# Ordering of the Pool engine's zero fill of the MoE output buffer and of its row gathers through DRAM

A Trainium2 kernel in raw Bass, reviewed for correctness before it was run.

## The reference

~~~python
import jax, jax.numpy as jnp
from jax import lax
import numpy as np
D_MODEL = 1024
BATCH = 1
SEQ = 256
DEPTH = 2
HEAD_DIM = 64
ROPE_THETA = 10000.0
NORM_EPS = 1e-6
GMLP_GROUPS = 4
GMLP_WIDTH = GMLP_GROUPS * HEAD_DIM
GMLP_CHUNK = 128
DIL_CONFIGS = ((128, 1), (512, 4), (2048, 16))
DIL_HEADS_PER_GROUP = 4
DIL_HEADS = DIL_HEADS_PER_GROUP * len(DIL_CONFIGS)
DIL_WIDTH = DIL_HEADS * HEAD_DIM
DIL_OUT_WIDTH = DIL_HEADS_PER_GROUP * HEAD_DIM
EVEN_IN = 2 * GMLP_WIDTH + 3 * DIL_WIDTH
EVEN_OUT = GMLP_WIDTH + DIL_OUT_WIDTH
MOBA_HEADS = 12
MOBA_WIDTH = MOBA_HEADS * HEAD_DIM
MOBA_BLOCK = 256
MOBA_TOPK = 3
MOBA_Q_CHUNK = 16
CONV_WIDTH = 256
CONV_TAPS = 3
ODD_IN = 3 * MOBA_WIDTH + 3 * CONV_WIDTH
ODD_OUT = MOBA_WIDTH + CONV_WIDTH
D_FF = 2816
N_EXPERTS = 8
TOP_K = 2
D_FF_EXPERT = 3584
N_EVEN = (DEPTH + 1) // 2
N_ODD = DEPTH // 2
kernel_name = "hybrid_gmlp_dilated_moba_shortconv_moe"
def rms_norm(x, g):
    xf = x.astype(jnp.float32)
    y = xf * lax.rsqrt(jnp.mean(xf * xf, axis=-1, keepdims=True) + NORM_EPS)
    return (y * g.astype(jnp.float32)).astype(x.dtype)
def rope_tables(seq):
    inv = 1.0 / (ROPE_THETA ** (jnp.arange(0, HEAD_DIM, 2, dtype=jnp.float32) / HEAD_DIM))
    ang = jnp.arange(seq, dtype=jnp.float32)[:, None] * inv[None, :]
    ang = jnp.concatenate([ang, ang], axis=-1)
    return jnp.cos(ang)[:, None, :], jnp.sin(ang)[:, None, :]
def apply_rope(x, cos, sin):
    xf = x.astype(jnp.float32)
    half = HEAD_DIM // 2
    rot = jnp.concatenate([-xf[..., half:], xf[..., :half]], axis=-1)
    return (xf * cos + rot * sin).astype(x.dtype)
def prep_qk(q, k, gq, gk, cos, sin):
    return apply_rope(rms_norm(q, gq), cos, sin), apply_rope(rms_norm(k, gk), cos, sin)
def swiglu(h, wg, wu, wd):
    return (jax.nn.silu(h @ wg) * (h @ wu)) @ wd
def gmlp_spatial_gating(z, v_gain, ws, bs):
    b, s, _ = z.shape
    z = jax.nn.gelu(z)
    u, v = z[..., :GMLP_WIDTH], z[..., GMLP_WIDTH:]
    v = rms_norm(v.reshape(b, s, GMLP_GROUPS, HEAD_DIM), v_gain.reshape(GMLP_GROUPS, HEAD_DIM))
    v = v.reshape(b, s // GMLP_CHUNK, GMLP_CHUNK, GMLP_GROUPS, HEAD_DIM)
    causal = jnp.tril(jnp.ones((GMLP_CHUNK, GMLP_CHUNK), dtype=bool))
    w = jnp.where(causal[None], ws, jnp.zeros_like(ws))
    y = jnp.einsum('gij,bcjgd->bcigd', w, v) + jnp.swapaxes(bs, 0, 1)[:, :, None]
    return u * y.reshape(b, s, GMLP_WIDTH)
def banded_causal_attention(q, k, v, band):
    n, L, h, dh = q.shape
    nb = -(-L // band)
    pad = nb * band - L
    def blocks(t):
        return jnp.pad(t, ((0, 0), (0, pad), (0, 0), (0, 0))).reshape(n, nb, band, h, dh)
    def with_prev(t):
        prev = jnp.pad(t[:, :-1], ((0, 0), (1, 0), (0, 0), (0, 0), (0, 0)))
        return jnp.concatenate([prev, t], axis=2)
    qb, kw, vw = blocks(q), with_prev(blocks(k)), with_prev(blocks(v))
    sc = jnp.einsum('nbqhd,nbkhd->nbhqk', qb, kw, preferred_element_type=jnp.float32) * (HEAD_DIM ** -0.5)
    qi = jnp.arange(band)[:, None] + band
    kj = jnp.arange(2 * band)[None, :]
    dist = qi - kj
    blk = jnp.arange(nb)[:, None, None]
    mask = (dist >= 0) & (dist <= band) & (blk * band - band + kj >= 0)
    sc = jnp.where(mask[None, :, None], sc, -jnp.inf)
    m = jnp.max(sc, axis=-1, keepdims=True)
    p = jnp.exp(sc - m)
    l = jnp.sum(p, axis=-1, keepdims=True)
    o = jnp.einsum('nbhqk,nbkhd->nbhqd', p, vw.astype(jnp.float32)) / l
    lse = (m + jnp.log(l))[..., 0]
    o = o.transpose(0, 1, 3, 2, 4).reshape(n, nb * band, h, dh)[:, :L]
    lse = lse.transpose(0, 1, 3, 2).reshape(n, nb * band, h)[:, :L]
    return o, lse
def to_strided(t, dil):
    b, s, h, dh = t.shape
    return t.reshape(b, s // dil, dil, h, dh).transpose(0, 2, 1, 3, 4).reshape(b * dil, s // dil, h, dh)
def from_strided(t, b, dil):
    rest = t.shape[2:]
    L = t.shape[1]
    t = t.reshape((b, dil, L) + rest)
    t = jnp.moveaxis(t, 1, 2)
    return t.reshape((b, L * dil) + rest)
def dilated_attention(q, k, v):
    b = q.shape[0]
    outs, lses = [], []
    for g, (window, dil) in enumerate(DIL_CONFIGS):
        hs = slice(g * DIL_HEADS_PER_GROUP, (g + 1) * DIL_HEADS_PER_GROUP)
        o, lse = banded_causal_attention(to_strided(q[:, :, hs], dil), to_strided(k[:, :, hs], dil),
                                         to_strided(v[:, :, hs], dil), window // dil)
        outs.append(from_strided(o, b, dil))
        lses.append(from_strided(lse, b, dil))
    w = jax.nn.softmax(jnp.stack(lses, axis=0), axis=0)
    return jnp.sum(w[..., None] * jnp.stack(outs, axis=0), axis=0)
def moba_attention(q, k, v):
    b, s, h, dh = q.shape
    q, k, v = (t.transpose(0, 2, 1, 3) for t in (q, k, v))
    nblk = -(-s // MOBA_BLOCK)
    pad = nblk * MOBA_BLOCK - s
    kb = jnp.pad(k, ((0, 0), (0, 0), (0, pad), (0, 0))).reshape(b, h, nblk, MOBA_BLOCK, dh)
    vb = jnp.pad(v, ((0, 0), (0, 0), (0, pad), (0, 0))).reshape(b, h, nblk, MOBA_BLOCK, dh)
    kmean = jnp.mean(kb.astype(jnp.float32), axis=3)
    pos = jnp.arange(s)
    own = pos // MOBA_BLOCK
    gate = jnp.einsum('bhsd,bhnd->bhsn', q.astype(jnp.float32), kmean)
    fully_past = jnp.arange(nblk)[None, :] < own[:, None]
    gate = jnp.where(fully_past, gate, -jnp.inf)
    top_val, top_idx = lax.top_k(gate, min(MOBA_TOPK, nblk))
    idx = jnp.concatenate([top_idx.astype(jnp.int32),
                           jnp.broadcast_to(own[None, None, :, None], (b, h, s, 1)).astype(jnp.int32)], axis=-1)
    valid = jnp.concatenate([jnp.isfinite(top_val), jnp.ones((b, h, s, 1), dtype=bool)], axis=-1)
    nc = s // MOBA_Q_CHUNK
    def chunks(t):
        return jnp.moveaxis(t.reshape((b, h, nc, MOBA_Q_CHUNK) + t.shape[3:]), 2, 0)
    bi = jnp.arange(b)[:, None, None, None]
    hi = jnp.arange(h)[None, :, None, None]
    offs = jnp.arange(MOBA_BLOCK)
    def attend(args):
        qc, ic, vc, pc = args
        kg = kb[bi, hi, ic]
        vg = vb[bi, hi, ic]
        sc = jnp.einsum('bhqd,bhqjnd->bhqjn', qc, kg, preferred_element_type=jnp.float32) * (HEAD_DIM ** -0.5)
        kpos = ic[..., None] * MOBA_BLOCK + offs
        mask = vc[..., None] & (kpos <= pc[None, None, :, None, None])
        sc = jnp.where(mask, sc, -jnp.inf)
        shp = sc.shape
        p = jax.nn.softmax(sc.reshape(shp[:3] + (-1,)), axis=-1).reshape(shp)
        return jnp.einsum('bhqjn,bhqjnd->bhqd', p, vg.astype(jnp.float32))
    out = lax.map(attend, (chunks(q), chunks(idx), chunks(valid), pos.reshape(nc, MOBA_Q_CHUNK)))
    out = jnp.moveaxis(out, 0, 2).reshape(b, h, s, dh)
    return out.transpose(0, 2, 1, 3)
def short_conv_mixer(bg, cg, xz, w):
    z = cg * xz
    s = z.shape[1]
    zp = jnp.pad(z, ((0, 0), (CONV_TAPS - 1, 0), (0, 0)))
    y = sum(w[t] * zp[:, t:t + s] for t in range(CONV_TAPS))
    return bg * y
def moe_swiglu(h, router_w, wg, wu, wd):
    logits = jnp.einsum('bsd,de->bse', h, router_w, preferred_element_type=jnp.float32)
    top_val, top_idx = lax.top_k(logits, TOP_K)
    gates = jax.nn.softmax(top_val, axis=-1)
    gate = jnp.einsum('bske,bsk->bse', jax.nn.one_hot(top_idx, N_EXPERTS, dtype=jnp.float32), gates).astype(h.dtype)
    out = jnp.zeros_like(h)
    for e in range(N_EXPERTS):
        out = out + gate[..., e:e + 1] * swiglu(h, wg[e], wu[e], wd[e])
    return out
def setup_inputs(seed: int = 0) -> dict:
    key = jax.random.key(seed)
    ks = jax.random.split(key, 22)
    def nrm(k, shape, scale):
        return jax.random.normal(k, shape, jnp.float32) * scale
    def gain(k, shape):
        return 1.0 + 0.02 * jax.random.normal(k, shape, jnp.float32)
    ne, no = N_EVEN, N_ODD
    return {
        'x': nrm(ks[0], (BATCH, SEQ, D_MODEL), 1.0),
        'norm_mix': gain(ks[1], (DEPTH, D_MODEL)),
        'norm_ffn': gain(ks[2], (DEPTH, D_MODEL)),
        'w_in_ab': nrm(ks[3], (ne, D_MODEL, EVEN_IN), D_MODEL ** -0.5),
        'gmlp_v_gain': gain(ks[4], (ne, GMLP_WIDTH)),
        'gmlp_ws': nrm(ks[5], (ne, GMLP_GROUPS, GMLP_CHUNK, GMLP_CHUNK), GMLP_CHUNK ** -0.5),
        'gmlp_bs': 1.0 + 0.1 * jax.random.normal(ks[6], (ne, GMLP_GROUPS, GMLP_CHUNK), jnp.float32),
        'dil_q_gain': gain(ks[7], (ne, HEAD_DIM)),
        'dil_k_gain': gain(ks[8], (ne, HEAD_DIM)),
        'w_out_ab': nrm(ks[9], (ne, EVEN_OUT, D_MODEL), EVEN_OUT ** -0.5),
        'ffn_w_gate': nrm(ks[10], (ne, D_MODEL, D_FF), D_MODEL ** -0.5),
        'ffn_w_up': nrm(ks[11], (ne, D_MODEL, D_FF), D_MODEL ** -0.5),
        'ffn_w_down': nrm(ks[12], (ne, D_FF, D_MODEL), D_FF ** -0.5),
        'w_in_cd': nrm(ks[13], (no, D_MODEL, ODD_IN), D_MODEL ** -0.5),
        'moba_q_gain': gain(ks[14], (no, HEAD_DIM)),
        'moba_k_gain': gain(ks[15], (no, HEAD_DIM)),
        'conv_w': nrm(ks[16], (no, CONV_TAPS, CONV_WIDTH), CONV_TAPS ** -0.5),
        'w_out_cd': nrm(ks[17], (no, ODD_OUT, D_MODEL), ODD_OUT ** -0.5),
        'router_w': nrm(ks[18], (no, D_MODEL, N_EXPERTS), D_MODEL ** -0.5),
        'moe_w_gate': nrm(ks[19], (no, N_EXPERTS, D_MODEL, D_FF_EXPERT), D_MODEL ** -0.5),
        'moe_w_up': nrm(ks[20], (no, N_EXPERTS, D_MODEL, D_FF_EXPERT), D_MODEL ** -0.5),
        'moe_w_down': nrm(ks[21], (no, N_EXPERTS, D_FF_EXPERT, D_MODEL), D_FF_EXPERT ** -0.5),
    }
def reference(x, norm_mix, norm_ffn, w_in_ab, gmlp_v_gain, gmlp_ws, gmlp_bs, dil_q_gain, dil_k_gain,
              w_out_ab, ffn_w_gate, ffn_w_up, ffn_w_down, w_in_cd, moba_q_gain, moba_k_gain, conv_w,
              w_out_cd, router_w, moe_w_gate, moe_w_up, moe_w_down):
    b, s, _ = x.shape
    cos, sin = rope_tables(s)
    for layer in range(DEPTH):
        i = layer // 2
        h = rms_norm(x, norm_mix[layer])
        if layer % 2 == 0:
            p = h @ w_in_ab[i]
            o1 = 2 * GMLP_WIDTH
            o2 = o1 + DIL_WIDTH
            o3 = o2 + DIL_WIDTH
            a_out = gmlp_spatial_gating(p[..., :o1], gmlp_v_gain[i], gmlp_ws[i], gmlp_bs[i])
            q = p[..., o1:o2].reshape(b, s, DIL_HEADS, HEAD_DIM)
            k = p[..., o2:o3].reshape(b, s, DIL_HEADS, HEAD_DIM)
            v = p[..., o3:].reshape(b, s, DIL_HEADS, HEAD_DIM)
            q, k = prep_qk(q, k, dil_q_gain[i], dil_k_gain[i], cos, sin)
            b_out = dilated_attention(q, k, v).reshape(b, s, DIL_OUT_WIDTH).astype(h.dtype)
            x = x + jnp.concatenate([a_out, b_out], axis=-1) @ w_out_ab[i]
            x = x + swiglu(rms_norm(x, norm_ffn[layer]), ffn_w_gate[i], ffn_w_up[i], ffn_w_down[i])
        else:
            p = h @ w_in_cd[i]
            o1 = MOBA_WIDTH
            o2 = 2 * MOBA_WIDTH
            o3 = 3 * MOBA_WIDTH
            o4 = o3 + CONV_WIDTH
            o5 = o4 + CONV_WIDTH
            q = p[..., :o1].reshape(b, s, MOBA_HEADS, HEAD_DIM)
            k = p[..., o1:o2].reshape(b, s, MOBA_HEADS, HEAD_DIM)
            v = p[..., o2:o3].reshape(b, s, MOBA_HEADS, HEAD_DIM)
            q, k = prep_qk(q, k, moba_q_gain[i], moba_k_gain[i], cos, sin)
            c_out = moba_attention(q, k, v).reshape(b, s, MOBA_WIDTH).astype(h.dtype)
            d_out = short_conv_mixer(p[..., o3:o4], p[..., o4:o5], p[..., o5:], conv_w[i])
            x = x + jnp.concatenate([c_out, d_out], axis=-1) @ w_out_cd[i]
            x = x + moe_swiglu(rms_norm(x, norm_ffn[layer]), router_w[i], moe_w_gate[i], moe_w_up[i], moe_w_down[i])
    return x
_drawn_inputs = setup_inputs
def setup_inputs(seed=0):
    import zlib
    import numpy as np
    out = dict(_drawn_inputs(seed))
    spreads = {}
    factors = {'gmlp_v_gain': 3.596,
     'dil_q_gain': 3.278,
     'dil_k_gain': 4.932,
     'moba_q_gain': 8.0,
     'moba_k_gain': 8.0}
    for name, (base, spread) in spreads.items():
        noise = np.random.default_rng([zlib.crc32(name.encode()), seed]).standard_normal(out[name].shape)
        drawn = base * np.exp(spread * noise) if base else spread * noise
        out[name] = __import__('jax').numpy.asarray(drawn.astype(out[name].dtype))
    for name, factor in factors.items():
        out[name] = (out[name] * factor).astype(out[name].dtype)
    return out
~~~

## The kernel before

This version failed with a data race:

~~~text
RaceCondition: Single-core race (core 0)
WRITE(moe_y_hi_94) without proper synchronization with prior op READ(x_scaled_69) which is PE instruction #2460, but this WRITE is only synchronized with PE instructions through #2458.
Prior Instruction I-3555 :  PE Matmult out=[dt.float32@psum_set+2176:[[4096, 128], [1, 128]]] in=[dt.float32@const_53_set:[[834, 128], [1, 128]], dt.float32@x_scaled_69_set+1024:[[2048, 128], [1, 128]]] start_tensor_calc=True stop_tensor_calc=True is_transpose=True tile_size=(128, 128) tile_position=(0, 0) 
Current Instruction I-746 :  PL Memset wait:S[x_rows_stored]>=16 out=[dt.float32@moe_y_hi_94_set:[[1024, 128], [1, 1024]]] mode=Const constant=0  update:S[zeroed]++1
~~~

Parts that the change does not touch are left out, as marked.

~~~python
from contextlib import ExitStack
import numpy as np
import concourse.bass as bass
from concourse import mybir
F32 = mybir.dt.float32
F32R = mybir.dt.float32r
BF16 = mybir.dt.bfloat16
I32 = mybir.dt.int32
ACT = mybir.ActivationFunctionType
ALU = mybir.AluOpType
AX = mybir.AxisListType
P = 128
SEQ, D = 256, 1024
TT = SEQ // P
KD = D // P
HD = 64
HH = HD // 2
GW = 256
GG = 4
HEADS = 12
QW = HEADS * HD
CW = 256
FF = 2816
FE = 3584
NE = 8
EPS = 1e-6
QSCALE = HD ** -0.5
NEG = -1e30
RING = 7
TILE = 4096
UNIT = 1024
SPLITS = 4
SLAB = 512
SLABS = FE // SLAB
JOB_TILES = 3 * SLABS
JOB_UNITS = JOB_TILES * TILE // UNIT
JOBS_MAX = NE + 3
JCOLS = JOBS_MAX + 1
OUT_CD_ORDER = (6, 7, 4, 5, 0, 1, 2, 3)
C_ID, C_IOTA, C_UP, C_ONE = 0, 128, 256, 384
C_COS, C_SIN, C_LT = 512, 640, 768
C_TOK = C_LT + 64
C_COLS = C_TOK + 2
EMPTY = 1024
M_DIL0, M_DIL1, M_CAUSAL = 0, 384, 1152
M_COLS = M_CAUSAL + 256
R_MIX, R_FFN, R_BS, R_CONV = 0, 16, 32, 36
R_ROWS = R_CONV + 6
B_DQ, B_DK, B_MQ, B_MK, B_GV = 0, 64, 128, 192, 256
# ... lines 50 to 115 left out
def decoder_trunk(nc, x, norm_mix, norm_ffn, w_in_ab, gmlp_v_gain, gmlp_ws, gmlp_bs, dil_q_gain, dil_k_gain,
# ... lines 117 to 120 left out
    U_MOE, T_MOE = len(units), len(tiles)
# ... lines 122 to 125 left out
    with ExitStack() as ctx:
# ... lines 127 to 191 left out
        x_rows = nc.dram_tensor("x_rows", (SEQ, D), F32, kind="Internal").ap()
        ps = ctx.enter_context(nc.psum_tensor("psum", [P, 8, 512], F32))
        ident = cst[:, C_ID:C_ID + P]
        def sem(name):
            return ctx.enter_context(nc.semaphore(name))
# ... lines 197 to 205 left out
        xs_act, xs_dve = sem("xs_act"), sem("xs_dve")
        xt_done, xt_hi, xt_lo = sem("xt_done"), sem("xt_hi"), sem("xt_lo")
        proj_act = sem("proj_act")
        sq_ready, sq_used = sem("squares_ready"), sem("squares_used")
# ... lines 210 to 212 left out
        router_hi_ready, router_lo_ready = sem("router_hi_ready"), sem("router_lo_ready")
        masks_loaded, x_rows_stored, x_rows_gathered = sem("masks_loaded"), sem("x_rows_stored"), sem("x_rows_gathered")
        slot_row_done, slot_row_ready = sem("slot_row_done"), sem("slot_row_ready")
        qkT_done, qkT_act, qkT_dve = sem("qkT_done"), sem("qkT_act"), sem("qkT_dve")
# ... lines 217 to 226 left out
        cnt_done, meta_ready = sem("counts_done"), sem("meta_ready")
        pick_ready, gather_done, xg_hi_ready, xg_lo_ready = (
            sem("pick_ready"), sem("gather_done"), sem("xg_hi_ready"), sem("xg_lo_ready"))
        silu_ready, h_ready = sem("silu_ready"), sem("h_ready")
        hT_done, hT_hi, hT_lo = sem("hT_done"), sem("hT_hi"), sem("hT_lo")
        y_zeroed, y_act, y_dve = sem("y_zeroed"), sem("y_act"), sem("y_dve")
        last_done, last_added = sem("last_done"), sem("last_added")
        comb_done, comb_added = sem("combine_done"), sem("combine_added")
        pickT_done, pickT_ready, zeroed = sem("pickT_done"), sem("pickT_ready"), sem("zeroed")
        out_stored = sem("out_stored")
        SS, MS, SD, RS = 0, 2, 4, 6
        HSS, HMS, HSD, HRS, HN = 16, 72, 128, 184, 56
        MX, NM, LS, RL = 240, 264, 288, 312
# ... lines 240 to 243 left out
        T_TMP, T_POS, T_OVER, T_OIDX, T_W, T_Q, T_JP, T_JG = 96, 112, 136, 144, 152, 176, 192, 216
        T_F, T_CMP, T_CMP2 = 240, 256, 384
        T_GTOK, T_GSLOT = 512, 514
# ... lines 247 to 265 left out
            act.activation(part(wh, u, w), raw_unit(u), ACT.Copy).then_inc(hi_ready, 1)
        def split_lo(dve, u):
            if u >= U_MOE:
                return
            w = units[u][4]
            dve.wait_ge(hi_ready, u + 1)
            dve.tensor_tensor(part(wl, u, w), raw_unit(u), part(wh, u, w).bitcast(F32),
                              ALU.subtract).then_inc(lo_ready, 1)
        def moe_raw(i, q):
            return raw[:, i % RING, q * UNIT:(q + 1) * UNIT]
        def moe_split_hi(act, j, v):
            i, q = divmod(v, TILE // UNIT)
            if q == 0:
                act.wait_ge(slot_loaded[i % RING],
                            16 * (T_MOE // RING + i // RING + 1) + j * (16 * JOB_TILES // RING))
            act.wait_ge(unit_used, j * JOB_UNITS + (U_MOE + v - SPLITS + 1))
            act.activation(wh[:, v % SPLITS, :], moe_raw(i, q), ACT.Copy).then_inc(hi_ready, 1)
        def moe_split_lo(dve, j, v):
            i, q = divmod(v, TILE // UNIT)
            dve.wait_ge(hi_ready, j * JOB_UNITS + (U_MOE + v + 1))
            dve.tensor_tensor(wl[:, v % SPLITS, :], moe_raw(i, q), wh[:, v % SPLITS, :].bitcast(F32),
                              ALU.subtract).then_inc(lo_ready, 1)
        job_steps = [("g", 0), ("u", 0)]
        for i in range(1, SLABS):
            job_steps += [("g", i), ("u", i), ("d", i - 1)]
        job_steps += [("d", SLABS - 1)]
        ROPE_HEADS = 3
        ROPE_PARTS = TT * HEADS // ROPE_HEADS
        def rope_part(eng, link, scratch, which, part_, roped):
            n = ROPE_HEADS
            w = n * HD
            t, h0 = divmod(part_ * n, HEADS)
            c0 = which * QW + h0 * HD
            v = pqk[:, t, c0:c0 + w].rearrange("p (h d) -> p h d", d=HD)
            t1 = scratch[:, 0:w].rearrange("p (h d) -> p h d", d=HD)
            t2 = scratch[:, w:2 * w].rearrange("p (h d) -> p h d", d=HD)
            cos = rope_t[:, 2 * which, t, :]
            sin = rope_t[:, 2 * which + 1, t, :]
            eng.tensor_tensor(t1, v, cos.unsqueeze(1).broadcast_to([P, n, HD]), ALU.mult)
            for a, b in ((0, HH), (HH, 0)):
                ins = eng.tensor_tensor(t2[:, :, a:a + HH], v[:, :, b:b + HH],
                                        sin[:, a:a + HH].unsqueeze(1).broadcast_to([P, n, HH]), ALU.mult)
            link(ins)
            link(eng.tensor_tensor(t1, t1, t2, ALU.add))
            rs = head_sums(HRS, which, t)[:, h0:h0 + n]
            ins = eng.tensor_tensor(v, t1, rs.unsqueeze(2).broadcast_to([P, n, HD]), ALU.mult)
            if part_ == ROPE_PARTS - 1:
                ins.then_inc(roped, 1)
            else:
                link(ins)
        heads_of = [[(n // 4, [g * 4 + n % 4 for g in range(3)]) for n in range(8)],
                    [(n // 4, [6 * (n % 4 // 2) + n % 2 + 2 * g for g in range(3)]) for n in range(8)]]
        score_banks = [(2,), (3,), (0,), (1,), (2, 3), (0, 1), (2, 3), (0, 1)]
        max_before = [0, 0, 0, 0, 2, 4, 5, 6]
        def scores_psum(n):
            b, keys = score_banks[n], P * len(score_banks[n])
            flat = ps[:, b[0]:b[0] + len(b), :].rearrange("p b f -> p (b f)")
            return flat[:, 0:4 * keys].rearrange("p (s k) -> p s k", k=keys)[:, 0:3, :]
        col_tiles = ((0, 1, 2, "g", 3, 4), (0, 1, 2, 3, 4))
        read_act = ((1, 2, 3, 4, 5, 6), (7, 8, 9, 10, 11))
        heads_order = ((0, 0), (0, 1), (1, 0), (1, 1), (0, 2), (1, 2))
        heads_banks = ((4, 5, 6, 7, 0, 1), (7, 0, 1, 2, 4, 5))
        QUARTER_BANKS = (5, 3, 4, 1)
        gain_rows = (R_MIX, R_FFN, R_MIX + KD, R_FFN + KD)
        nblk = sum(w // P for w in widths)
        block_slab = [s for s, w in enumerate(widths) for _ in range(w // P)]
        block_first = [sum(w // P for w in widths[:s]) for s in range(len(widths))]
        block = ctx.enter_context(nc.Block())
        @block.sync
        def _(sp):
            sp.dma_start(xres[:, :, :], x[0].rearrange("(t p) d -> p t d", p=P)).then_inc(x_loaded, 16)
            sp.dma_start(cst[:, :], const_f32).then_inc(const_loaded, 16)
            sp.dma_start(par_rows[R_MIX:R_MIX + 16, :], norm_mix.rearrange("l (k p) -> (l k) p", p=P)).then_inc(par_loaded, 16)
            sp.dma_start(par_rows[R_FFN:R_FFN + 16, :], norm_ffn.rearrange("l (k p) -> (l k) p", p=P)).then_inc(par_loaded, 16)
            sp.dma_start(par_rows[R_BS:R_BS + 4, :], gmlp_bs[0]).then_inc(par_loaded, 16)
            sp.dma_start(par_rows[R_CONV:R_CONV + 6, :], conv_w[0].rearrange("t (k p) -> (t k) p", p=P)).then_inc(par_loaded, 16)
            for t, (src, nrow, ncol) in enumerate(tiles):
                if t >= RING:
                    sp.wait_ge(lo_ready, tile_last[t - RING] + 1)
                dst = raw[:, t % RING, 0:nrow * ncol].rearrange("p (k f) -> p k f", f=ncol)
                if t == 0:
                    h = nrow // 2
                    sp.dma_start(dst[:, 0:h, :], src[:, 0:h, :]).then_inc(first_part_loaded, 16)
                    sp.dma_start(dst[:, h:nrow, :], src[:, h:nrow, :]).then_inc(slot_loaded[0], 16)
                else:
                    sp.dma_start(dst, src).then_inc(slot_loaded[t % RING], 16)
                if t == 0:
                    for src, at_, n in ((dil_q_gain, B_DQ, HD), (dil_k_gain, B_DK, HD), (moba_q_gain, B_MQ, HD),
                                        (moba_k_gain, B_MK, HD), (gmlp_v_gain, B_GV, GW)):
                        sp.dma_start(row_src[0:1, at_:at_ + n], src).then_inc(rows_loaded, 16)
                    sp.dma_start(ws_in[:, :, :], gmlp_ws[0].rearrange("g i j -> i g j")).then_inc(ws_loaded, 16)
                if t == RING - 1:
                    sp.dma_start(router[:, :, :], router_w[0].rearrange("(k p) e -> p k e", p=P)).then_inc(router_loaded, 16)
            def job_loads(e, j, static_first):
                for i, (kind, s) in enumerate(job_steps):
                    if static_first and i < RING:
                        sp.wait_ge(lo_ready, tile_last[T_MOE - RING + i] + 1)
                    else:
                        sp.wait_ge(lo_ready, j * JOB_UNITS + (U_MOE + (i - RING + 1) * (TILE // UNIT)))
                    if kind == "d":
                        src = moe_w_down[0, e, s * SLAB:(s + 1) * SLAB, :]
                        dst = raw[:, i % RING, :].rearrange("p (k f) -> p k f", k=4)
                    else:
                        w = moe_w_gate if kind == "g" else moe_w_up
                        src = w[0, e, :, s * SLAB:(s + 1) * SLAB]
                        dst = raw[:, i % RING, :].rearrange("p (k f) -> p k f", k=KD)
                    if len(src.shape) == 3:
                        src = src.rearrange("o (k p) f -> p (o k) f", p=P)
                    else:
                        src = src.rearrange("(k p) f -> p k f", p=P)
                    sp.dma_start(dst, src).then_inc(slot_loaded[i % RING], 16)
            job_loads(0, 0, True)
            with sp.Fori(1, NE - 1) as j:
                job_loads(bass.ds(j, 1), j, False)
            sp.wait_ge(meta_ready, 1)
            jobs = sp.value_load(meta[0:1, 0:1], min_val=NE, max_val=JOBS_MAX)
            with sp.Fori(NE - 1, jobs) as j:
                e = sp.value_load(meta[0:1, bass.ds(j - (NE - 2), 1)], min_val=0, max_val=NE - 1)
                job_loads(bass.ds(e, 1), j, False)
            sp.wait_ge(lo_ready, jobs * JOB_UNITS + (U_MOE - JOB_UNITS + (2 * RING + 1) * (TILE // UNIT)))
            sp.dma_start(raw[0:1, 0, 0:P], const_f32[0:1, 0:P]).then_inc(slot_loaded[0], 16)
            for n in range(2 * TT):
                half, t = divmod(n, TT)
                cs = slice(half * 512, half * 512 + 512)
                sp.wait_ge(last_added, n + 1)
                sp.dma_start(out[0, t * P:(t + 1) * P, cs], xres[:, t, cs]).then_inc(out_stored, 16)
            sp.wait_ge(out_stored, 16 * 2 * TT)
        @block.gpsimd
        def _(pool):
            pool.wait_ge(ws_loaded, 16)
            pool.affine_select(out=ws_in[:, :, :], in_=ws_in[:, :, :], compare_op=ALU.is_ge, fill=0.0, base=0,
                               pattern=[[0, GG], [-1, P]], channel_multiplier=1).then_inc(ws_masked, 1)
            pool.dma_start(msk[:, :], const_mask).then_inc(masks_loaded, 16)
            n = [0]
            def step(ins):
                n[0] += 1
                ins.then_inc(pool_chain, 1)
                pool.wait_ge(pool_chain, n[0])
            def rope_k(layer):
                pool.wait_ge(head_rstd, layer + 1)
                pool.wait_ge(rope_ready, layer + 1)
                for part_ in range(ROPE_PARTS):
                    rope_part(pool, step, tmp[:, 1, :], 1, part_, k_roped)
            def rope_tables(gq, gk):
                for n, g in enumerate((gq, gk)):
                    gain = rowpar[:, g:g + HD]
                    for half in range(2):
                        lo = half * HH
                        hi = HH - lo
                        last = pool.tensor_tensor(
                            rope_t[:, 2 * n + 1, :, lo:lo + HH],
                            cst[:, C_SIN:C_SIN + TT * HD].rearrange("p (t d) -> p t d", t=TT)[:, :, lo:lo + HH],
                            gain[:, hi:hi + HH].unsqueeze(1).broadcast_to([P, TT, HH]), ALU.mult)
                    last = pool.tensor_tensor(
                        rope_t[:, 2 * n, :, :],
                        cst[:, C_COS:C_COS + TT * HD].rearrange("p (t d) -> p t d", t=TT),
                        gain.unsqueeze(1).broadcast_to([P, TT, HD]), ALU.mult)
                last.then_inc(rope_ready, 1)
            pool.wait_ge(row_ready, 1)
            pool.wait_ge(const_loaded, 16)
            rope_tables(B_DQ, B_DK)
            rope_k(0)
            pool.wait_ge(gv_rstd, 1)
            v = uv[:, :, GW:2 * GW].rearrange("p t (g d) -> p t g d", g=GG)
            for t in range(TT):
                rs = small[:, HRS + t * GG:HRS + (t + 1) * GG]
                step(pool.tensor_tensor(v[:, t], v[:, t], rs.unsqueeze(2).broadcast_to([P, GG, HD]), ALU.mult))
            pool.tensor_tensor(uv[:, :, GW:2 * GW], uv[:, :, GW:2 * GW],
                               rowpar[:, B_GV:B_GV + GW].unsqueeze(1).broadcast_to([P, TT, GW]),
                               ALU.mult).then_inc(gv_ready, 1)
            pool.wait_ge(q_roped, 1)
            pool.wait_ge(k_roped, 1)
            rope_tables(B_MQ, B_MK)
            rope_k(1)
            pool.wait_ge(cv_z, 1)
            pool.wait_ge(cv_copied, 2)
            conv_s = rowpar[:, B_GV:B_GV + SEQ]
            taps = [colpar[:, R_CONV + 2 * t:R_CONV + 2 * t + 2] for t in range(3)]
            for c in range(2):
                step(pool.tensor_scalar(conv_y[:, c, :], conv_z[:, c, :], taps[2][:, c:c + 1], None, ALU.mult))
            for back in (1, 2):
                for c in range(2):
                    step(pool.tensor_scalar(conv_s[:, 0:SEQ - back], conv_z[:, c, 0:SEQ - back],
                                            taps[2 - back][:, c:c + 1], None, ALU.mult))
                    step(pool.tensor_tensor(conv_y[:, c, back:SEQ], conv_y[:, c, back:SEQ],
                                            conv_s[:, 0:SEQ - back], ALU.add))
            pool.tensor_tensor(conv_y[:, :, :], conv_y[:, :, :], conv_b[:, :, :], ALU.mult).then_inc(cv_ready, 1)
            pool.wait_ge(ct_lo, 6)
            pool.memset(rt[:, T_GSLOT:T_GSLOT + 1], 0.0)
            pool.memset(rt[:, T_JP:T_JP + TT * JCOLS], -1.0)
            pool.memset(rt[:, T_JG:T_JG + TT * JCOLS], 0.0).then_inc(zeroed, 1)
            pool.tensor_copy(count_t[:, :, :],
                             cst[:, C_UP:C_UP + 2 * P].rearrange("p (n f) -> p n f", n=2)).then_inc(count_ready, 1)
            pool.memset(pick_t[:, :, :].bitcast(F32), 0.0)
            pool.memset(y_lo[:, :].bitcast(F32), 0.0)
            pool.memset(xg_rows[:, :], 0.0)
            pool.wait_ge(xs_act, 8)
            pool.wait_ge(xs_dve, 8)
            pool.dma_start(x_rows.rearrange("(t p) d -> p t d", p=P), xs[:, :, :]).then_inc(x_rows_stored, 16)
            pool.wait_ge(x_rows_stored, 16)
            pool.memset(y_hi[:, :].bitcast(F32), 0.0).then_inc(zeroed, 1)
            def gather_rows(j1, first_job):
                pool.wait_ge(slot_row_ready, j1 + 1)
                if first_job:
                    pool.wait_ge(zeroed, 2)
                else:
                    pool.wait_ge(gather_done, 2 * j1)
                pool.indirect_dma_start(
                    out=xg_rows[:, :], out_offset=None, in_=x_rows[:, :],
                    in_offset=bass.IndirectOffsetOnAxis(ap=slot_row[:, 0:1], axis=0),
                    bounds_check=SEQ - 1, oob_is_err=False).then_inc(x_rows_gathered, 16)
            gather_rows(0, True)
            pool.wait_ge(meta_ready, 1)
            jobs = pool.value_load(meta[0:1, 0:1], min_val=NE, max_val=JOBS_MAX)
            with pool.Fori(0, jobs) as j:
                gather_rows(j + 1, False)
        @block.tensor
        def _(pe):
            def three(out_, sh, sl, mh_, ml_, start, stop):
                pe.matmul(out_, sh, mh_, start=start, stop=False)
                pe.matmul(out_, sh, ml_, start=False, stop=False)
                return pe.matmul(out_, sl, mh_, start=False, stop=stop)
            def setup():
                pe.wait_ge(const_loaded, 16)
                pe.wait_ge(par_loaded, 64)
                pe.transpose(ps[:, 0, 0:R_ROWS], par_rows[0:R_ROWS, :], cst[0:R_ROWS, 0:R_ROWS]).then_inc(setup_pe, 1)
            def setup_rows():
                pe.wait_ge(rows_loaded, 80)
                pe.matmul(bank(4), cst[0:1, C_ONE:C_ONE + P], row_src[0:1, :], start=True, stop=True).then_inc(setup_pe, 1)
            def setup_ws():
                pe.wait_ge(ws_masked, 1)
                for g in range(GG):
                    mm = pe.transpose(ps[:, 5, g * P:(g + 1) * P], ws_in[:, g, :], ident)
                mm.then_inc(setup_pe, 1)
            def norm_T(n):
                for q in range(4):
                    pe.wait_ge(xs_act, 2 * n + q // 2 + 1)
                    pe.wait_ge(xs_dve, 2 * n + q // 2 + 1)
                    for kk in range(2):
                        for t in range(TT):
                            k = 2 * q + kk
                            mm = pe.transpose(ps[:, 4 + q, (kk * TT + t) * P:(kk * TT + t + 1) * P],
                                              xs[:, t, k * P:(k + 1) * P], ident)
                    mm.then_inc(xt_done, 1)
            def project(u0, u1, layer):
                u, c = u0, 0
                while u < u1:
                    t = units[u][0]
                    ncol = tiles[t][2]
                    b = (c % 2) * 2
                    if c == 1 and layer == 0:
                        setup_rows()
                        setup_ws()
                    if c >= 2:
                        pe.wait_ge(proj_act, read_act[layer][c - 2])
                    while u < u1 and units[u][0] == t:
                        _, r0, n, _, w = units[u]
                        pe.wait_ge(lo_ready, u + 1)
                        for r in range(n):
                            k = r0 + r
                            if c == 0 and k % 2 == 0:
                                pe.wait_ge(xt_lo, 8 * layer + k // 2 + 1)
                            for tt in range(TT):
                                sl = slice(tt * P, tt * P + P)
                                mm = three(ps[:, b + tt, 0:ncol], act_hi[:, k, sl], act_lo[:, k, sl],
                                           part(wh, u, w)[:, r, :], part(wl, u, w)[:, r, :], k == 0, k == KD - 1)
                        mm.then_inc(unit_used, 1)
                        u += 1
                    c += 1
            def heads_T(layer):
                pe.wait_ge(q_roped, layer + 1)
                pe.wait_ge(row_ready, 1)
                pe.wait_ge(wsT_ready, 1)
                pe.wait_ge(k_roped, layer + 1)
                for i, (which, b0) in enumerate(heads_order):
                    bank_ = heads_banks[layer][i]
                    if i == (4, 0)[layer]:
                        pe.wait_ge(proj_act, (6, 11)[layer])
                    if layer == 1 and i == 4:
                        pe.wait_ge(cv_copied, 1)
                        pe.wait_ge(cv_z, 1)
                    for bb in range(2):
                        for t in range(TT):
                            blk = 2 * b0 + bb
                            c0 = which * QW + blk * P
                            mm = pe.transpose(ps[:, bank_, (bb * TT + t) * P:(bb * TT + t + 1) * P],
                                              pqk[:, t, c0:c0 + P], ident)
                    mm.then_inc(qkT_done, 1)
            def gmlp():
                pe.wait_ge(gv_ready, 1)
                pe.wait_ge(wsT_ready, 1)
                pe.wait_ge(qkT_dve, 3)
                pe.wait_ge(qkT_act, 3)
                for t in range(TT):
                    for g in range(GG):
                        c = (t * GG + g) * HD
                        mm = pe.matmul(ps[:, 6, c:c + HD], ws_t[:, g, :], uv[:, t, GW + g * HD:GW + (g + 1) * HD],
                                       start=True, stop=True)
                mm.then_inc(gy_done, 1)
            def attention(layer):
                items = heads_of[layer]
                o0 = 8 * layer
                def scores(n):
                    tt, hs = items[n]
                    if max_before[n]:
                        pe.wait_ge(max_ready, o0 + max_before[n])
                    for seg, h in enumerate(hs):
                        lo = (h % 2) * HD
                        mm = pe.matmul(scores_psum(n)[:, seg, :], qT[lo:lo + HD, h // 2, tt * P:(tt + 1) * P],
                                       kT[lo:lo + HD, h // 2, 0:P * (tt + 1)], start=True, stop=True)
                    mm.then_inc(s_done, 1)
                def turn(n):
                    pe.wait_ge(p_ready, o0 + n + 1)
                    if n >= 1:
                        pe.wait_ge(pT_ready, o0 + n)
                    for b in range(3 * (items[n][0] + 1)):
                        mm = pe.transpose(ps[:, 4 + b // 4, (b % 4) * P:(b % 4 + 1) * P],
                                          probs[:, n % 2, b * P:(b + 1) * P], ident)
                    mm.then_inc(pT_done, 1)
                def outputs(n):
                    tt, hs = items[n]
                    pe.wait_ge(pT_ready, o0 + n + 1)
                    if n >= 2:
                        pe.wait_ge(o_ready, o0 + n - 1)
                    if n == 1 and layer == 0:
                        pe.wait_ge(gcat_ready, 1)
                    for seg, h in enumerate(hs):
                        for kb in range(tt + 1):
                            b = seg * (tt + 1) + kb
                            if layer == 0:
                                o = ps[:, 7 - n % 2, 0:HD]
                                st, sp_ = b == 0, b == 3 * (tt + 1) - 1
                            else:
                                o = ps[:, 7 - n % 2, seg * HD:(seg + 1) * HD]
                                st, sp_ = kb == 0, kb == tt
                            mm = pe.matmul(o, probs_t[:, n % 2, b * P:(b + 1) * P],
                                           pv[:, kb, h * HD:(h + 1) * HD], start=st, stop=sp_)
                    mm.then_inc(o_done, 1)
                for n in range(3):
                    if n in (0, 2):
                        ready = 3 * layer + (2 if layer == 1 and n == 0 else 3)
                        pe.wait_ge(qkT_act, ready)
                        pe.wait_ge(qkT_dve, ready)
                    scores(n)
                if layer == 0:
                    gmlp()
                for n in range(8):
                    turn(n)
                    if n >= 1:
                        outputs(n - 1)
                    if n < 5:
                        scores(n + 3)
                if layer == 1:
                    pe.wait_ge(ct_lo, 3)
                    out_units(1, 0, 1)
                outputs(7)
                if layer == 1:
                    out_units(1, 1, 2)
            def cat_T(layer):
                if layer == 1:
                    pe.wait_ge(pT_ready, 16)
                pe.wait_ge(o_ready, 8 * (layer + 1))
                pe.wait_ge(max_ready, 8 * (layer + 1))
                for r in range(2 + layer):
                    for bb in range(2):
                        for t in range(TT):
                            blk = 2 * r + bb
                            src = cat_ab[:, t, blk * P:(blk + 1) * P] if layer == 0 else cat_c[t][:, blk * P:(blk + 1) * P]
                            mm = pe.transpose(ps[:, 4 * layer + r, (bb * TT + t) * P:(bb * TT + t + 1) * P], src, ident)
                    mm.then_inc(ct_done, 1)
            def out_units(layer, n0, n1):
                u0, u1 = (first["out_ab"], first["ffn"]) if layer == 0 else (first["out_cd"], first["moe"])
                for n in range(n0, n1):
                    u = u0 + n
                    k = n if layer == 0 else OUT_CD_ORDER[n]
                    pe.wait_ge(lo_ready, u + 1)
                    for tt in range(TT):
                        for half in range(2):
                            cs = slice(half * 512, half * 512 + 512)
                            sl = slice(tt * P, tt * P + P)
                            mm = three(bank(4 - 4 * layer + 2 * tt + half), act_hi[:, k, sl], act_lo[:, k, sl],
                                       wh[:, u % SPLITS, cs], wl[:, u % SPLITS, cs], n == 0, u == u1 - 1)
                        if u == u1 - 1 and tt == 0:
                            mm.then_inc(sum_done, 1)
                    mm.then_inc(unit_used, 1)
            def ffn():
                u = first["ffn"]
                for s in range(len(widths) + 1):
                    if s < len(widths):
                        for bb in range(widths[s] // P):
                            b = block_first[s] + bb
                            if b >= 4:
                                pe.wait_ge(fh_ready, b - 3)
                            for which in range(2):
                                pe.wait_ge(lo_ready, u + 1)
                                o = ps[:, b % 4, which * SEQ:(which + 1) * SEQ]
                                for k in range(KD):
                                    if b == 0 and which == 0 and k % 2 == 0:
                                        pe.wait_ge(xt_lo, 4 + k // 2 + 1)
                                    mm = three(o, part(wh, u, P)[:, k, :], part(wl, u, P)[:, k, :],
                                               act_hi[:, k, :], act_lo[:, k, :], k == 0, k == KD - 1)
                                mm.then_inc(unit_used, 1)
                                u += 1
                    if s >= 1:
                        for c in range(widths[s - 1] // P):
                            b = block_first[s - 1] + c
                            pe.wait_ge(fh_lo_ready, b + 1)
# ... lines 673 to 734 left out
            pe.matmul(ps[:, 1, 16:24], ones, sel[1], start=False, stop=True).then_inc(cnt_done, 1)
            def gather(j1):
                pe.wait_ge(x_rows_gathered, 16 * j1 + 16)
                for k in range(KD):
                    mm = pe.transpose(ps[:, 1 if k < 4 else 3, (k % 4) * P:(k % 4 + 1) * P],
                                      xg_rows[:, k * P:(k + 1) * P], ident)
                    if k % 4 == 3:
                        mm.then_inc(gather_done, 1)
            def slot_rows(j1):
                pe.wait_ge(pick_ready, j1 + 1)
                for t in range(TT):
                    mm = pe.matmul(ps[:, 5, 0:1], pick[:, t, :].bitcast(F32), cst[:, C_TOK + t:C_TOK + t + 1],
# ... lines 747 to 757 left out
            def transpose_h(j, i):
# ... lines 759 to 763 left out
                mm.then_inc(hT_done, 1)
            pe.wait_ge(zeroed, 2)
            for half in range(2):
                mm = pe.matmul(bank(6 + half), pick_t[:, 0, :], y_hi[:, 0:512], start=True, stop=True)
# ... lines 768 to 828 left out
        def _(act):
            def norm(n):
# ... lines 831 to 846 left out
                for q in range(4):
                    act.wait_ge(xt_done, 4 * n + q + 1)
                    for kk in range(2):
                        k = 2 * q + kk
# ... lines 851 to 988 left out
            act.preload_act_table(ACT.Silu)
            def gathered(j1):
                for k in range(KD):
                    if k % 4 == 0:
                        act.wait_ge(gather_done, 2 * j1 + (k // 4 + 1))
                    g = gain_rows[3] + k
                    ins = act.activation(xg_hi[:, k, :], ps[:, 1 if k < 4 else 3, (k % 4) * P:(k % 4 + 1) * P], ACT.Copy,
# ... lines 996 to 1035 left out
        def _(dve):
# ... lines 1037 to 1271 left out
            def r2(c):
                return rt[:, c:c + TT * NE]
            dve.wait_ge(zeroed, 1)
            dve.wait_ge(lg_done, 1)
            lg2 = ps[:, 0, 0:2 * TT * NE].rearrange("p (t h e) -> p t h e", t=TT, h=2)
# ... lines 1277 to 1308 left out
            def choose(jn):
# ... lines 1310 to 1312 left out
                ins.then_inc(pick_ready, 1)
            def slot_rows(j1):
                dve.wait_ge(slot_row_done, j1 + 1)
                dve.tensor_scalar(slot_row[:, 0:1], ps[:, 5, 0:1], float(EMPTY), None, ALU.add).then_inc(slot_row_ready, 1)
            def gathered(j1, halves=(0, 1)):
                for k in range(KD // 2 * halves[0], KD // 2 * (halves[-1] + 1)):
                    if k % 4 == 0:
                        dve.wait_ge(xg_hi_ready, 2 * j1 + (k // 4 + 1))
                    g = gain_rows[3] + k
                    ins = dve.scalar_tensor_tensor(
# ... lines 1323 to 1428 left out
_INS = ["x", "norm_mix", "norm_ffn", "w_in_ab", "gmlp_v_gain", "gmlp_ws", "gmlp_bs", "dil_q_gain", "dil_k_gain",
        "w_out_ab", "ffn_w_gate", "ffn_w_up", "ffn_w_down", "w_in_cd", "moba_q_gain", "moba_k_gain", "conv_w",
        "w_out_cd", "router_w", "moe_w_gate", "moe_w_up", "moe_w_down"]
def kernel(**inputs):
# ... lines 1433 to 1436 left out
    for name in _INS:
        a = np.ascontiguousarray(inputs[name])
        arrays[f"in_{name}"] = a
        args.append(nc.dram_tensor(f"in_{name}", a.shape, mybir.dt.from_np(a.dtype), kind="ExternalInput").ap())
    for name, a in zip(("const_f32", "const_mask"), constant_tables()):
        arrays[name] = a
        args.append(nc.dram_tensor(name, a.shape, mybir.dt.from_np(a.dtype), kind="ExternalInput").ap())
    args.append(nc.dram_tensor("out", (1, SEQ, D), F32, kind="ExternalOutput").ap())
# ... lines 1445 to 1448 left out
~~~

## The change

The MoE stage stores the scaled rows `xs` to a DRAM scratch `x_rows` and fetches each job's rows back by indirect DMA into `xg_rows`. `y_hi` shares SBUF with `xs`, so its zero fill now also waits until TensorE has finished all four rounds of `norm_T` transposes. `gather_rows` is rearranged. A later job first waits until TensorE has consumed the previous rows, and every job waits for its row indices and for the stored `x_rows`.

~~~diff
--- before.py
+++ after.py
@@ -462,15 +462,15 @@
             pool.wait_ge(xs_act, 8)
             pool.wait_ge(xs_dve, 8)
             pool.dma_start(x_rows.rearrange("(t p) d -> p t d", p=P), xs[:, :, :]).then_inc(x_rows_stored, 16)
             pool.wait_ge(x_rows_stored, 16)
+            pool.wait_ge(xt_done, 16)
             pool.memset(y_hi[:, :].bitcast(F32), 0.0).then_inc(zeroed, 1)
             def gather_rows(j1, first_job):
+                if not first_job:
+                    pool.wait_ge(gather_done, 2 * j1)
                 pool.wait_ge(slot_row_ready, j1 + 1)
-                if first_job:
-                    pool.wait_ge(zeroed, 2)
-                else:
-                    pool.wait_ge(gather_done, 2 * j1)
+                pool.wait_ge(x_rows_stored, 16)
                 pool.indirect_dma_start(
                     out=xg_rows[:, :], out_offset=None, in_=x_rows[:, :],
                     in_offset=bass.IndirectOffsetOnAxis(ap=slot_row[:, 0:1], axis=0),
                     bounds_check=SEQ - 1, oob_is_err=False).then_inc(x_rows_gathered, 16)
~~~

## The check

The check is the build for the chip, then a run in the instruction-level simulator with its race detector on. The run must end, and the outputs must be finite and agree with the reference within bounds. The ways it can end:

A. it passes
B. a data race: two accesses to the same memory (SBUF, PSUM or DRAM) that nothing orders, a PSUM bank conflict among them
C. a semaphore race: a wait that different increments can meet, or an increment or clear that is not ordered with a wait and can change what the wait sees
D. deadlock or hang: instructions wait on each other for ever, whether the build finds the cycle, the simulator stops, or the run times out
E. NaN or inf turns up in an output or on the way
F. wrong values: finite, but they differ from the reference by more than the check allows
G. a read of memory that was never written or still holds another tile's data, or an access out of bounds
H. the build refuses the kernel: no space, an operand or instruction that the hardware rules do not allow, or a check of the builder such as low-precision accumulation
I. the chip stops the program with an error

## The review, before the run

**The reported race.** The memset of `y_hi` overwrote bytes of `x_scaled` that a PE transpose was still reading. The output offset 2176 is bank 4, column 128. That is the second transpose of a `norm_T` round (`4 + q` with q=0, kk=0, t=1).

Pool had waited for the writers (`xs_act` 8, `xs_dve` 8) and for its own DMA read (`x_rows_stored` 16), but not for TensorE. Each `norm_T(n)` increments `xt_done` four times, so rounds 0 to 3 give exactly 16. The last increment sits on the last transpose of q=3, and PE finishes in order. `pool.wait_ge(xt_done, 16)` therefore covers every `norm_T` read of `xs`. All visible accesses to `xs` are now ordered before the memset.

**Deadlock from the new wait.** `norm_T(3)` needs `xs_act` and `xs_dve` up to 8, which do not depend on the second `zeroed` increment. `pe.wait_ge(zeroed, 2)` stands after the router counts, hence after `norm_T(3)`. The new wait closes no cycle. DVE waits only for `zeroed` 1, which is signalled earlier.

**The dropped wait, the place of least trust.** `gather_rows(0, True)` used to wait for `zeroed` 2. That ordered the indirect DMA's write of `xg_rows` after `pool.memset(xg_rows[:, :], 0.0)`. Issuing a DMA from Pool's own stream does not show that an earlier Pool memset has completed. `x_rows_stored` does not show it either.

What remains is a transitive path:
- The `y_hi` memset increments `zeroed` to 2, after the earlier memsets.
- PE passes `pe.wait_ge(zeroed, 2)` and then runs `slot_rows(0)`, which signals `slot_row_done`.
- DVE signals `slot_row_ready`, and Pool waits for it.

This holds if PE calls `slot_rows(0)` after its `zeroed` wait. The wait and zeroing matmuls directly follow the helper definitions. The eleven lines hidden after `slot_rows` begins look filled by its tail and one helper, so the call most likely comes later. The detector evidently follows transitive order: it credited Pool with PE through #2458, although Pool had not visibly waited on a PE semaphore there.

**Reuse of `xg_rows`.** Job j1 ≥ 1 waits for `gather_done` 2·j1. `gather` increments twice (k=3 and k=7), so all reads of the previous rows are complete. Swapping the two waits changes nothing.

**`x_rows_gathered`.** PE waits for 16·j1+16. The next DMA starts only after the previous gather was consumed, so two DMAs never share the count in flight.

**`slot_row`.** The DMA reads it after `slot_row_ready` j1+1. DVE rewrites it after the next `slot_row_done`, which should follow `gather(j1)` in PE order. The call sites are hidden.

**DRAM.** `x_rows` is fully stored in (t p) row order before any gather. The repeated `x_rows_stored` wait is already satisfied.

**Indices and uninitialised reads.** An empty slot sums to 0 and becomes `EMPTY` = 1024, above the bound of 255, so its row is skipped. The row holds zeros from the memset or finite rows of an earlier job, and its one-hot column is empty. The extra job at j1 = jobs ≤ 11 fits `JCOLS` = 12.

**PSUM.** `slot_rows` uses bank 5, and `gather` uses banks 1 and 3. These are also in `QUARTER_BANKS`. Reuse against the combine depends on hidden call order and `comb_added` waits. The earlier run stopped before any of this was checked.

**Build and numerics.** Only waits changed, so shapes and dtypes are those that already built. The gathered rows are fp32 copies and fp32 transposes, so values should not move.

The visible suspicions close. The remainder lies in the hidden job loop, where the gather path had not yet been exercised.

A 64%, B 20%, C 1%, D 6%, E 1%, F 4%, G 2%, H 1%, I 1%.

Forecast: A.

## The result

The version passed the check.

## Why

**The zero fill of `y_hi`.** The run before the change decides this place. There `WRITE(moe_y_hi_94)` was ordered with PE only through #2458, and the read of `x_scaled_69` by PE #2460 lay beyond that.

The operands of #2460 identify the read. The output starts at element 2176 = 4·512 + 128, which is bank 4, column 128. The input starts at element 1024 of a 2048-element row, which is t=1, k=0. Both match `norm_T` at q=0, kk=0, t=1. The operands do not give the round n.

The old waits covered other parties. `xs_act` 8 and `xs_dve` 8 say that the rows were written, and `x_rows_stored` 16 says that the DMA had read them. None says that TensorE had finished reading.

The new line `pool.wait_ge(xt_done, 16)` does. `norm_T` executes `mm.then_inc(xt_done, 1)` once for each of four q, after the last transpose of that q. Four rounds give 16, and the sixteenth increment sits on the last transpose of the fourth round. The Trainium skill's "TensorE: Matmul & The Clock Gate" says that matmuls finish in program order, so this count covers the earlier transposes too.

The rearranged gathers stand after the memset in Pool's code and cannot order it. The added wait is therefore what removed this race.

**Small slips here, not run.** A threshold of 12 would admit the memset before the fourth round had finished its reads. A threshold of 17 would hang if 16 is the whole total. The wait placed after the memset would leave the reported race as it was.

**Progress.** The fourth round's transposes wait on `xs_act` and `xs_dve`, and these writes also precede the memset through Pool's own waits. TensorE's `pe.wait_ge(zeroed, 2)` stands later in its code. The run ended, so the count of 16 is reached and no cycle exists.

**The first gather.** The change drops `pool.wait_ge(zeroed, 2)` before an indirect DMA that writes `xg_rows`, which Pool has just zeroed. `x_rows_stored` does not order that memset, because issuing the store from Pool's own stream does not show that an earlier Pool memset has completed.

A longer path can do it. The `y_hi` memset, later in Pool's code than the `xg_rows` memset, raises `zeroed` to 2. TensorE passes its wait, `slot_rows(0)` leads to `slot_row_done`, DVE raises `slot_row_ready`, and Pool waits with `pool.wait_ge(slot_row_ready, j1 + 1)`.

The path needs Pool to finish its memsets in order, since the `xg_rows` memset carries no increment of its own. It also needs TensorE's call of `slot_rows(0)` to follow its `zeroed` wait, and that call is in lines left out. The pass shows that the detector found the accesses ordered. It does not show whether this path or its treatment of Pool's own order did so.

**Later gathers.** `gather` raises `gather_done` twice per job, at k=3 and k=7. Before job j1, `pool.wait_ge(gather_done, 2 * j1)` thus covers all reads of the previous rows. Both this wait and the one on `slot_row_ready` stand before the DMA, so exchanging them changes nothing. A threshold of 2·j1 − 1 would not by itself cover the second four transposes; whether the wait on `slot_row_ready` would cover them depends on the order of calls in lines left out (not run).

**The DRAM rows.** Pool waits for the full 16 of `x_rows_stored` before the first gather. The repeated wait inside `gather_rows` adds nothing, since Pool has already passed the same threshold.

**Not settled.** The order of calls in the job loop, the reuse of banks 1, 3 and 5, and the rewriting of `slot_row` rest partly on lines left out. The pass covers them only as one result.

## On a chip

The Trainium skill's "GPSIMD Engine Reference" says that consecutive Pool instructions are no barrier between the Q7 cores; whether the first gather into `xg_rows` for that reason needs a semaphore path from the memset on a chip is not shown. Whether the simulator models that is not shown, and part of the path lies in code left out. Nothing shown settles how the numbers come out on a chip.

## The review in hindsight

The forecast was right. The deciding step was to turn offset 2176 into bank 4, column 128, recognise the `norm_T` transpose, and count four increments in each of four rounds to "exactly 16". That showed the new threshold falls on the last read in `norm_T` and not merely near it.

The review also saw that dropping the wait on `zeroed` could open a second race, looked for a replacement path, and said which hidden call it depended on. It supported the detector's transitive order with the credit through #2458, although no visible Pool wait names a PE semaphore before that point. This was sound reasoning from the message.

One sentence goes slightly beyond the evidence: "The earlier run stopped before any of this was checked." The message names the memset, which precedes the gathers in Pool's code, and TensorE's `gather` waits on `x_rows_gathered`, so for `gather` the sentence holds if the run stopped at the report. For `slot_rows` the message does not say how far TensorE had come. The choice of A did not depend on it.

## What to carry to other kernels

Before a buffer is filled over memory that another tensor used, list every engine and DMA that read or wrote the old tensor and check that each one's last access is ordered before the fill; waits on its writers, or on one reader such as a DMA, do not by themselves cover the other readers. Take the threshold from a count of increments over all rounds and check that the last one sits on the last read. When a direct wait is dropped, write out the path through other engines that replaces it and check the place of each call on it.
